# A change to a kernel

A Trainium2 kernel in Tile for eight cores. Each change is traced through the code before it is run; then its result is given, and at the end why.

## The inputs

From the reference program:

~~~python
D_MODEL = 1024
BATCH = 1
SEQ = 512
DEPTH = 1
DEC_BATCH = 1
DEC_SEQ = 512
PAST_LEN = 128
D_RNN = 1280
LRU_BLOCKS = 16
LRU_BW = D_RNN // LRU_BLOCKS
LRU_C = 8.0
LRU_CONV = 4
ATT_GROUPS = ((128, 1), (512, 4), (2048, 16))
N_GROUPS = len(ATT_GROUPS)
HEADS_PER_GROUP = 8
HEAD_DIM = 64
ATT_COLS = N_GROUPS * HEADS_PER_GROUP * HEAD_DIM
ATT_OUT = HEADS_PER_GROUP * HEAD_DIM
ROT_DIM = HEAD_DIM // 4
ROPE_THETA = 500000.0
D_FF = 3 * D_MODEL
FFN_CONV = 3
EPS = 1e-6
NEG = -1e30
IN_COLS = 2 * D_RNN + 3 * ATT_COLS + 2 * D_MODEL
kernel_name = 'hybrid_rglru_dilated_attn_encoder'
_drawn_inputs = setup_float32
def setup_float32(seed: int = 0) -> dict:
    key = jax.random.key(0)
    ks = jax.random.split(key, 24)
    f32 = jnp.float32
    nrm = lambda k, s, sc: jax.random.normal(k, s, f32) * sc
    u = jax.random.uniform(ks[9], (DEPTH, 2, D_RNN), f32, minval=0.9, maxval=0.999)
    a0 = u ** (1.0 / LRU_C)
    lam = jnp.log(a0) - jnp.log1p(-a0)
    return {
        'x_prompt': nrm(ks[0], (BATCH, SEQ, D_MODEL), 1.0),
        'x_sample': nrm(ks[1], (DEC_BATCH, DEC_SEQ, D_MODEL), 1.0),
        'norm1_g': 1.0 + nrm(ks[2], (DEPTH, D_MODEL), 0.02),
        'w_in': nrm(ks[3], (DEPTH, D_MODEL, IN_COLS), D_MODEL ** -0.5),
        'lru_conv_w': nrm(ks[4], (DEPTH, LRU_CONV, D_RNN), LRU_CONV ** -0.5),
        'lru_conv_b': nrm(ks[5], (DEPTH, D_RNN), 0.02),
        'lru_wa': nrm(ks[6], (DEPTH, 2, LRU_BLOCKS, LRU_BW, LRU_BW), LRU_BW ** -0.5),
        'lru_ba': nrm(ks[7], (DEPTH, 2, D_RNN), 0.02),
        'lru_wx': nrm(ks[8], (DEPTH, 2, LRU_BLOCKS, LRU_BW, LRU_BW), LRU_BW ** -0.5),
        'lru_bx': nrm(ks[10], (DEPTH, 2, D_RNN), 0.02),
        'lru_lambda': lam,
        'w_lru_out': nrm(ks[11], (DEPTH, D_RNN, D_MODEL), D_RNN ** -0.5),
        'q_norm_g': 1.0 + nrm(ks[12], (DEPTH, N_GROUPS, HEAD_DIM), 0.02),
        'k_norm_g': 1.0 + nrm(ks[13], (DEPTH, N_GROUPS, HEAD_DIM), 0.02),
        'w_att_out': nrm(ks[14], (DEPTH, ATT_OUT, D_MODEL), ATT_OUT ** -0.5),
        'w_o': nrm(ks[15], (DEPTH, D_MODEL, D_MODEL), D_MODEL ** -0.5),
        'norm2_g': 1.0 + nrm(ks[16], (DEPTH, D_MODEL), 0.02),
        'w_up': nrm(ks[17], (DEPTH, D_MODEL, 2 * D_FF), D_MODEL ** -0.5),
        'ffn_conv_w': nrm(ks[18], (DEPTH, FFN_CONV, D_FF), FFN_CONV ** -0.5),
        'ffn_conv_b': nrm(ks[19], (DEPTH, D_FF), 0.02),
        'w_down': nrm(ks[20], (DEPTH, D_FF, D_MODEL), D_FF ** -0.5),
    }
def setup_float32(seed=0):
    import zlib
    import numpy as np
    out = dict(_drawn_inputs(seed))
    spreads = {}
    factors = {'norm1_g': 5.418,
     'lru_ba': 21.409,
     'lru_bx': 8.0,
     'q_norm_g': 8.0,
     'k_norm_g': 8.0,
     'norm2_g': 14.489,
     'ffn_conv_b': 21.005}
    for name, (base, spread) in spreads.items():
        noise = np.random.default_rng([zlib.crc32(name.encode()), seed]).standard_normal(out[name].shape)
        drawn = base * np.exp(spread * noise) if base else spread * noise
        out[name] = __import__('jax').numpy.asarray(drawn.astype(out[name].dtype))
    for name, factor in factors.items():
        out[name] = (out[name] * factor).astype(out[name].dtype)
    return out
def setup_inputs():
    return {k: jnp.asarray(v).astype(jnp.bfloat16) for k, v in setup_float32(0).items()}
~~~

## The kernel

This version passes the check below.

~~~python
import contextlib
import ml_dtypes
import numpy as np
import concourse.bass as bass
import concourse.tile as tile
from concourse import mybir
from concourse.kernels.custom_comms.operand import DstId, remote_transfer
from concourse.libnrt import PhysicalAddress, logical_to_physical_core_id
from concourse.replica_groups import get_dma_mask_from_physical
BF = mybir.dt.bfloat16
F32 = mybir.dt.float32
I32 = mybir.dt.int32
ACT = mybir.ActivationFunctionType
ALU = mybir.AluOpType
AX = mybir.AxisListType
D = 1024
S = 512
DR = 1280
W = 130
NEG = -1e30
NQ = 4
CQ = 1024 // NQ
EPS = 1e-6
def input_shard_spec():
    return {}
def _consts():
    bf = ml_dtypes.bfloat16
    ident = np.eye(128, dtype=np.float32)
    mask = np.zeros((128, 4, 512), np.float32)
    for t in range(4):
        for m in range(128):
            r, i = divmod(m, 32)
            q = 128 * t + 4 * i + r
            key = 128 * t - 64 + np.arange(256)
            mask[m, t, :256] = np.where((key >= 0) & (key < S) & (np.abs(q - key) <= 64), 0, NEG)
            j = np.arange(128)
            mask[m, t, 256:384] = np.where(np.abs(32 * t + i - j) <= 64, 0, NEG)
            mask[m, t, 384:512] = np.where((32 * t + i - j) % 4 == 0, 0, NEG)
    res = np.zeros((128, W), np.float32)
    res[np.arange(128), np.arange(128) + 1] = 2.0
    edge = np.zeros((128, W), np.float32)
    edge[[0, 2], 0] = 2.0
    edge[[1, 3], W - 1] = 2.0
    pos = np.arange(S, dtype=np.float64)
    inv = 500000.0 ** (-np.arange(0, 16, 2, dtype=np.float64) / 16)
    ang = (pos[:, None] * inv[None, :]).reshape(4, 128, 8).transpose(1, 0, 2)
    cos = np.concatenate([np.cos(ang)] * 2, -1).astype(np.float32)
    sin = np.concatenate([-np.sin(ang), np.sin(ang)], -1).astype(np.float32)
    packed = np.concatenate([ident, res, edge, mask.reshape(128, -1)], 1).astype(bf)
    trig = np.stack([cos, sin], 1).reshape(128, 128).astype(np.float32)
    return packed, trig
def _split_engines(src, dsts):
    free = [get_dma_mask_from_physical(src, d) for d in dsts]
    left, masks = 0xFFFF, [0] * len(dsts)
    per = 16 // len(dsts)
    for i in sorted(range(len(dsts)), key=lambda k: bin(free[k]).count("1")):
        mine = [e for e in range(16) if (free[i] & left) >> e & 1][:per]
        assert len(mine) == per
        masks[i] = sum(1 << e for e in mine)
        left &= ~masks[i]
    return masks
def _place(arm):
    rank = arm.logical % 8
    first = arm.logical - rank
    phys = [logical_to_physical_core_id(first + r, arm.node_id_4, trn_type="TRN2") for r in range(8)]
    return rank, phys
def kernel(tc, ins, outs):
    nc = tc.nc
    es = contextlib.ExitStack()
    with es:
        _body(tc, nc, ins, outs, es)
def _body(tc, nc, ins, outs, es):
    packed_np, trig_np = _consts()
    packed_d = nc.inline_tensor(packed_np, name="k_packed")
    trig_d = nc.inline_tensor(trig_np, name="k_trig")
    def ids(engine):
        p = engine.partition_id()
        return p, p % 4
    sp_pid, sp_j = ids(nc.sync)
    po_pid, po_j = ids(nc.gpsimd)
    ac_pid, ac_j = ids(nc.scalar)
    ve_pid, ve_j = ids(nc.vector)
    batch = {"a": ac_pid // 4, "v": ve_pid // 4, "p": po_pid // 4}
    xp, xs = ins["x_prompt"][0], ins["x_sample"][0]
    w_in = ins["w_in"][0].rearrange("(k p) c -> p k c", p=128)
    w_up = ins["w_up"][0].rearrange("(k p) c -> p k c", p=128)
    w_o = ins["w_o"][0].rearrange("(k p) c -> p k c", p=128)
    w_dn = ins["w_down"][0].rearrange("(f p) c -> p f c", p=128)
    cst = es.enter_context(tc.sbuf_pool(name="cst", bufs=1))
    wpool = es.enter_context(tc.sbuf_pool(name="wpool", bufs=16))
    xch = es.enter_context(tc.sbuf_pool(name="xch", bufs=1))
    ps = es.enter_context(tc.psum_pool(name="ps", bufs=1))
    def bank(tag, bufs, shape, dt=F32):
        return ps.tile(shape, dt, tag=tag, bufs=bufs, name=tag)
    ident_t = cst.tile([128, 128], BF, name="ident_t")
    ident = ident_t[:]
    packed = cst.tile([128, 2 * W + 2048], BF, name="packed")
    resid = packed[:, 0:W]
    edge = packed[:, W : 2 * W]
    masks = packed[:, 2 * W :].rearrange("p (t c) -> p t c", t=4)
    trig = cst.tile([128, 2, 4, 16], F32, name="trig")
    ones = cst.tile([128, 128], BF, name="ones")
    p64 = cst.tile([61, 64], BF, name="p64")
    p128 = cst.tile([104, 128], BF, name="p128")
    p8 = cst.tile([8, 128], BF, name="p8")
    pg = cst.tile([128, 8], F32, name="pg")
    pl = cst.tile([128, 5, 3], F32, name="pl")
    pb = cst.tile([128, 3, 5], F32, name="pb")
    sp = cst.tile([128, 5], F32, name="sp")
    spa = cst.tile([128, 5], F32, name="spa")
    spw = cst.tile([128, 5], F32, name="spw")
    ii = cst.tile([128, 64], BF, name="ii")
    gs = cst.tile([128, 3], F32, name="gs")
    pc = cst.tile([128, 104], F32, name="pc")
    xh4 = cst.tile([4, D], BF, name="xh4")
    epst = cst.tile([128, 1], F32, name="epst")
    xo = cst.tile([128, 8, W], BF, name="xo")
    xown = cst.tile([128, D], BF, name="xown")
    stgL = xch.tile([128, 4, 2, W], BF, name="stgL")
    stgM = xch.tile([64, 4, W], BF, name="stgM")
    stgA = xch.tile([128, 4, W], BF, name="stgA")
    rcvL = xch.tile([128, 4, 2, W], BF, name="rcvL")
    rcvM = xch.tile([128, 2, W], BF, name="rcvM")
    tg = xch.tile([128, 2, 8, W], BF, name="tg")
    rcvA = xch.tile([128, 4, W], BF, name="rcvA")
    yall = nc.dram_tensor("yall", [NQ, 8, 128, D // NQ], BF)
    ny = []
    ccs = contextlib.ExitStack()
    cc = ccs.enter_context(
        tc.collective(replica_groups=[list(range(8))], shared_outs=[rcvL[:], rcvM[:], rcvA[:], yall[:]], sems=2 + NQ)
    )
    p1 = contextlib.ExitStack()
    pa = contextlib.ExitStack()
    pha = pa.enter_context(tc.sbuf_pool(name="pha", bufs=1, side="right"))
    ph1 = p1.enter_context(tc.sbuf_pool(name="ph1", bufs=1))
    tmp = p1.enter_context(tc.sbuf_pool(name="tmp", bufs=2))
    X = ph1.tile([128, 4, 2, D], BF, tag="X", name="X")
    xnT = pha.tile([128, 8, 640], BF, name="xnT")
    def wtile():
        return wpool.tile([128, 3072], BF, tag="w", name="w")
    def ld(dst, src):
        return nc.sync.dma_start(out=dst, in_=src)
    P, V, A, T = nc.gpsimd, nc.vector, nc.scalar, nc.tensor
    wab = ph1.tile([128, 3, 2, 640], BF, tag="wab", name="wab")
    tc.keep_in_program_order(V.memset(epst[:], EPS))
    tc.keep_in_program_order(V.memset(ones[:], 1.0))
    warm = bank("S", 2, [128, 512])
    for _ in range(48):
        T.matmul(warm[:, 0:128], ones[:], ones[:], start=True, stop=True)
    dummy = cst.tile([128, 1], F32, name="dummy")
    A.activation(dummy[:], epst[:], ACT.Sqrt)
    tc.keep_in_program_order(V.memset(wab[:].rearrange("p a b c -> p (a b c)"), 0.0))
    V.memset(xh4[:], 0.0)
    P.dma_start(out=ident, in_=packed_d[:, 0:128])
    P.dma_start(out=p8[:], in_=ins["norm1_g"][0].rearrange("(r c) -> r c", c=128))
    for t in range(4):
        for b, src in ((0, xp), (1, xs)):
            c = (sp_pid < 4) if b == 0 else (ac_pid >= 4)
            (nc.sync, A)[b].dma_start(out=X[:, t, b, :], in_=src[128 * t : 128 * t + 128, :], cond=c)
    o320 = po_j * 320
    P.dma_start(
        out=p64[0:20, :],
        in_=ins["lru_conv_w"][0][:, bass.ds(o320, 320)].rearrange("v (b c) -> v b c", c=64),
    )
    P.dma_start(out=p64[20:25, :], in_=ins["lru_conv_b"][0][bass.ds(o320, 320)].rearrange("(b c) -> b c", c=64))
    for i, nm in enumerate(("lru_ba", "lru_bx", "lru_lambda")):
        P.dma_start(
            out=p64[25 + 10 * i : 35 + 10 * i, :],
            in_=ins[nm][0][:, bass.ds(o320, 320)].rearrange("v (b c) -> v b c", c=64),
        )
    P.dma_start(out=p64[55:58, :], in_=ins["q_norm_g"][0])
    P.dma_start(out=p64[58:61, :], in_=ins["k_norm_g"][0])
    wl = [wtile()[:, 0:2560].rearrange("p (k c) -> p k c", k=4) for _ in range(2)]
    for h in range(2):
        ks = slice(4 * h, 4 * h + 4)
        ld(wl[h][:, :, 0:320], w_in[:, ks, bass.ds(sp_j * 320, 320)])
        ld(wl[h][:, :, 320:384], w_in[:, ks, bass.ds(sp_j * 320 + (DR + 256), 64)])
        ld(wl[h][:, :, 384:640], w_in[:, ks, bass.ds(sp_j * 320 + DR, 256)])
    wab_loads = []
    for wi, nm in enumerate(("lru_wa", "lru_wx")):
        for b in range(4):
            for r0, r1 in ((0, 80), (0, 48), (0, 80), (0, 16))[b : b + 1] + {1: ((48, 80),), 3: ((16, 80),)}.get(b, ()):
                for c0, c1 in (((0, 80),), ((0, 80),), ((0, 80),), ((0, 16), (16, 80)))[b]:
                    g, c = 80 * b + r0, 80 * b + c0
                    if c < 256:
                        dst = wab[:, g // 128, wi, 0:512].rearrange("p (d c) -> p d c", d=2)[:, :, c : c + c1 - c0]
                    else:
                        dst = wab[:, g // 128, wi, 512:640].rearrange("p (d c) -> p d c", d=2)
                    wab_loads.append(
                        (
                            dst[g % 128 : g % 128 + r1 - r0],
                            ins[nm][0][:, bass.ds(sp_j * 4 + b, 1), r0:r1, c0:c1].rearrange("d o r c -> r (d o) c"),
                        )
                    )
    grow = pha.tile([128, 2, 3, 2, 16], F32, name="grow")
    growb = pha.tile([128, 2, 3, 16], BF, name="growb")
    for i, nm in enumerate(("q_norm_g", "k_norm_g")):
        P.dma_start(out=growb[:, i], in_=ins[nm][0][None, :, 0:16].to_broadcast([128, 3, 16]))
    P.dma_start(out=trig[:], in_=trig_d[:, :].rearrange("p (a t c) -> p a t c", a=2, t=4))
    P.dma_start(out=packed[:], in_=packed_d[:, 128:])
    wqk = [wtile()[:].rearrange("p (k c) -> p k c", k=4) for _ in range(2)]
    for h in range(2):
        for i in range(6):
            ld(
                wqk[h][:, :, 128 * i : 128 * i + 128],
                w_in[:, 4 * h : 4 * h + 4, bass.ds(sp_j * 128 + (2 * DR + 512 * i), 128)],
            )
            for _ in range(2):
                if wab_loads:
                    ld(*wab_loads.pop(0))
    wv = wtile()[:].rearrange("p (k c) -> p k c", k=8)
    for i in range(3):
        ld(wv[:, :, 128 * i : 128 * i + 128], w_in[:, :, bass.ds(sp_j * 128 + (2 * DR + 512 * (i + 6)), 128)])
    GB = [(0, 3), (3, 3), (6, 2)]
    wg = []
    for b0, n in GB:
        for ab in range(2):
            t = wtile()[:].rearrange("p (k c) -> p k c", k=8)
            c0 = 7168 + 1024 * ab + 128 * b0
            ld(t[:, :, 0 : 128 * n], w_in[:, :, c0 : c0 + 128 * n])
            wg.append(t)
    for b, src in ((0, xp), (1, xs)):
        for side in range(2):
            off = (po_j * 128 + 511) % 512 if side == 0 else (po_j * 128 + 128) % 512
            lo, hi = (4 * b + 1, 4 * b + 4) if side == 0 else (4 * b, 4 * b + 3)
            cnd = (po_pid + 8 - lo) % 8 < (hi - lo)
            P.dma_start(out=xh4[2 * b + side : 2 * b + side + 1, :], in_=src[bass.ds(off, 1), :], cond=cnd)
    P.dma_start(out=p128[0:8, :], in_=ins["norm2_g"][0].rearrange("(r c) -> r c", c=128))
    P.dma_start(out=p128[8:80, :], in_=ins["ffn_conv_w"][0].rearrange("j (f c) -> j f c", c=128))
    P.dma_start(out=p128[80:104, :], in_=ins["ffn_conv_b"][0].rearrange("(f c) -> f c", c=128))
    lot = [wtile()[:].rearrange("p (b c) -> p b c", b=3) for _ in range(5)]
    def loa(i):
        return lot[i // 3][:, i % 3, :]
    wlr = ins["w_lru_out"][0]
    for i in range(8):
        r = 320 * (i // 2) + 128 * (i % 2)
        ld(loa(i), wlr[r : r + 128, :])
    for i in range(4):
        r = 320 * i + 256
        ld(loa(8 + i // 2)[64 * (i % 2) : 64 * (i % 2) + 64, :], wlr[r : r + 64, :])
    for i in range(4):
        ld(loa(10 + i), ins["w_att_out"][0][128 * i : 128 * i + 128, :])
    wo = []
    for b0, n in GB:
        t = wtile()[:].rearrange("p (k c) -> p k c", k=8)
        ld(t[:, :, 0 : 128 * n], w_o[:, :, 128 * b0 : 128 * (b0 + n)])
        wo.append(t)
    ffn = [[None] * 3 for _ in range(8)]
    ffn_next = iter([(i, q) for i in range(8) for q in range(3)])
    recent = []
    def load_ffn(n, pool, after=None, paced=False):
        for _ in range(n):
            i, q = next(ffn_next)
            t = pool.tile([128, 3072], BF, tag="w", name="w")
            if q < 2:
                v = t[:].rearrange("p (k c) -> p k c", k=8)
                c0 = 3072 * q + 384 * i
                d = ld(v, w_up[:, :, c0 : c0 + 384])
            else:
                v = t[:].rearrange("p (b c) -> p b c", b=3)
                d = ld(v, w_dn[:, 3 * i : 3 * i + 3, :])
            for dep in (after, recent[-2] if len(recent) > 1 and paced else None):
                if dep is not None:
                    tc.add_manual_dep(
                        d.ins,
                        dep.ins.name,
                        mybir.DependencyInfo(mybir.DependencyClass.Sync, mybir.DependencyReason.DATA),
                        reason="keeps the DMA queue short for the exchanges",
                    )
            after = None
            recent.append(d)
            ffn[i][q] = v
    load_ffn(2, wpool)
    V.memset(stgL[:, 0, :, 0:1], 0.0)
    V.memset(stgL[:, 3, :, 129:130], 0.0)
    V.memset(stgM[:, 0, 0:1], 0.0)
    V.memset(stgM[:, 3, 129:130], 0.0)
    V.memset(stgA[:, 0, 0:1], 0.0)
    V.memset(stgA[:, 3, 129:130], 0.0)
    V.memset(xnT[:, :, 0:64], 0.0)
    V.memset(xnT[:, :, 576:640], 0.0)
    pt0 = bank("tp", 1, [128, 8], BF)
    T.transpose(pt0[:], p8[:], ident[0:8, 0:8])
    V.tensor_copy(pg[:], pt0[:])
    V.tensor_tensor(ii[:], ident[:, 0:64], ident[:, 64:128], ALU.add)
    xns, rss = [], []
    xnB = tmp.tile([128, 5, 512], BF, tag="wsq", bufs=1, name="xnB")
    for t in range(4):
        if t < 2:
            xn = tmp.tile([128, D], BF, tag="a", bufs=2, name="xn")[:]
        else:
            xn = xnB[:, 2 * t - 4 : 2 * t - 2, :].rearrange("p a c -> p (a c)")
        ssq = tmp.tile([128, 1], F32, name="ssq")
        rs = tmp.tile([128, 1], F32, name="rs", bufs=4)
        xa = X[:, t, bass.ds(batch["a"], 1), :].rearrange("p o c -> p (o c)")
        tc.keep_in_program_order(A.activation(xn, xa, ACT.Square, accum_out=ssq[:]))
        tc.keep_in_program_order(A.activation(rs[:], ssq[:], ACT.Sqrt, scale=1.0 / D, bias=epst[:]))
        V.reciprocal(rs[:], rs[:])
        xns.append(xn)
        rss.append(rs)
    for t in range(4):
        xn = xns[t]
        xv = X[:, t, bass.ds(batch["v"], 1), :].rearrange("p o c -> p (o c)")
        V.tensor_scalar(xn, xv, rss[t][:], None, ALU.mult)
        tp = bank(("tp", "g2")[t % 2], 1, [128, 8, 128], BF)
        for k in range(8):
            T.transpose(tp[:, k, :], xn[:, 128 * k : 128 * k + 128], ident)
        cols = slice(64 + 128 * t, 192 + 128 * t)
        nv = 8 if t == 0 else 4
        V.tensor_tensor(
            xnT[:, 0:nv, cols], tp[:, 0:nv], pg[:, 0:nv][:, :, None].to_broadcast([128, nv, 128]), ALU.mult
        )
        for k in range(nv, 8):
            A.activation(xnT[:, k, cols], tp[:, k], ACT.Copy, scale=pg[:, k : k + 1])
    xtT = xnT[:, :, 64:576]
    P.tensor_copy(
        xown[:], X[:, bass.ds(po_j, 1), bass.ds(batch["p"], 1), :].rearrange("p a b c -> p (a b c)")
    )
    pt = bank("tp", 1, [128, 64], BF)
    T.transpose(pt[0:64, 0:61], p64[:], ident[0:61, 0:61])
    T.transpose(pt[64:128, 0:61], p64[:], ident[0:61, 0:61])
    V.memset(pl[:], 0.0)
    ptc = pt[:, 0:25].rearrange("p (v b) -> p v b", b=5)
    V.tensor_copy(pl[0:64], ptc[0:64, :, 0:5:2])
    V.tensor_copy(pl[64:128, :, 0:2], ptc[64:128, :, 1:5:2])
    V.tensor_copy(pl[64:128, :, 2:3], ptc[64:128, :, 4:5])
    ptb = pt[:, 25:55].rearrange("p (k d b) -> p k b d", k=3, d=2)
    for h in range(2):
        hp = slice(64 * h, 64 * h + 64)
        V.tensor_copy(pb[hp, :, 0:4].rearrange("p k (t d) -> p k t d", t=2), ptb[hp, :, h : h + 3 : 2, :])
        V.tensor_copy(pb[hp, :, 4], ptb[hp, :, 4, h])
    qkg = cst.tile([128, 6], F32, name="qkg")
    V.tensor_copy(qkg[:], pt[:, 55:61])
    V.scalar_tensor_tensor(gs[:], qkg[:, 0:3], 0.125, qkg[:, 3:6], ALU.mult, ALU.mult)
    V.memset(gs[0:16, :], 0.125)
    V.memset(gs[64:80, :], 0.125)
    dg = pha.tile([128, 4, 3, 128], BF, name="dg")
    for j in range(4):
        for t in range(2):
            V.tensor_scalar(dg[:, j, t, :], ident, pl[:, j, t : t + 1], None, ALU.mult)
        for h in range(2):
            V.tensor_scalar(
                dg[0:64, j, 2, 64 * h : 64 * h + 64], ident[0:64, 0:64], pl[0:64, j, 2:3], None, ALU.mult
            )
    P.tensor_copy(grow[:, :, :, 0, :], growb[:])
    P.tensor_copy(grow[:, :, :, 1, :], growb[:])
    ropec = pha.tile([128, 4, 12, 16], BF, name="ropec")
    ropes = pha.tile([128, 4, 12, 16], BF, name="ropes")
    g12 = grow[:].rearrange("p a g h c -> p (a g h) c")
    for t in range(4):
        P.tensor_tensor(ropec[:, t], trig[:, 0, t][:, None, :].to_broadcast([128, 12, 16]), g12, ALU.mult)
        P.tensor_tensor(
            ropes[:, t, :, 0:8], trig[:, 1, t, 0:8][:, None, :].to_broadcast([128, 12, 8]), g12[:, :, 8:16], ALU.mult
        )
        P.tensor_tensor(
            ropes[:, t, :, 8:16], trig[:, 1, t, 8:16][:, None, :].to_broadcast([128, 12, 8]), g12[:, :, 0:8], ALU.mult
        )
    P.tensor_copy(xo[:], xnT[:, :, bass.ds(po_j * 128 + 63, W)])
    def proj(lhs, n, parts=1):
        m = bank("mm", 2, [128, 512])
        for h in range(parts):
            cs = slice(512 // parts * h, 512 // parts * (h + 1))
            for k in range(8):
                T.matmul(m[0:n, cs], lhs(k), xtT[:, k, cs], start=k == 0, stop=k == 7)
        return m
    xl = [pha.tile([128, 515], BF, name=f"xl{t}") for t in range(3)]
    xc = [pha.tile([128, 512], BF, name=f"xc{t}") for t in range(3)]
    gt = [ph1.tile([128, 512], BF, name=f"gt{t}") for t in range(3)]
    NP = [128, 128, 64]
    graw = tmp.tile([64, 512], BF, bufs=1, name="graw")
    for t in range(3):
        V.memset(xl[t][:, 0:2], 0.0)
        V.memset(xl[t][:, 514:515], 0.0)
    for t in range(3):
        m = proj(lambda k: wl[k // 4][:, k % 4, 128 * t : 128 * t + 128], 128, 2)
        n = NP[t]
        A.copy(xl[t][0:n, 2:514], m[0:n])
        if t == 0:
            A.activation(sp[:], pb[:, 2, :], ACT.Softplus, scale=-1.0)
            V.tensor_scalar(spa[:], sp[:], -8.0, None, ALU.mult)
            V.tensor_scalar(spw[:], sp[:], 4.0, None, ALU.mult)
        if t == 2:
            A.copy(graw[:], m[64:128])
    for t in range(3):
        n = NP[t]
        m = bank("mm", 2, [128, 512])
        for j in range(4):
            T.matmul(m[:], dg[0:n, j, t, :], xl[t][0:n, j : j + 512], start=j == 0, stop=j == 3)
        A.activation(xc[t][:], m[:], ACT.Identity, bias=pl[:, 4, t : t + 1])
    QS = [(0, 0), (0, 1), (1, 0), (1, 1), (2, 0)]
    pairs = {0: (0, 1), 1: (0, 1, 2), 2: (1, 2)}
    wsq = tmp.tile([128, 5, 512], BF, tag="wsq", bufs=1, name="wsq")
    shared = ph1.tile([128, 4096], F32, tag="X", name="shared")
    ra_ = shared[:, 0:2560].rearrange("p (q c) -> p q c", q=5)
    raws = shared[:, 2560:4096].bitcast(BF).rearrange("p (t a c) -> p t a c", t=4, c=64)
    rr, vv = [], []
    for q, (t, d) in enumerate(QS):
        col = 256 * d + 128 * t if t < 2 else 512
        for wi in range(2):
            m = bank("mm", 2, [128, 512])
            src = pairs[t]
            for i, ti in enumerate(src):
                kk = NP[ti]
                T.matmul(
                    m[:], wab[0:kk, ti, wi, col : col + 128], xc[ti][0:kk], start=i == 0, stop=i == len(src) - 1
                )
            z = ra_[:, q] if wi == 0 else tmp.tile([128, 512], BF, tag="v", bufs=5, name="z")[:]
            tc.keep_in_program_order(A.activation(z, m[:], ACT.Sigmoid, bias=pb[:, wi, q : q + 1]))
            (rr, vv)[wi].append(z)
        P.tensor_tensor(vv[q], vv[q], xc[t][:], ALU.mult)
        tc.keep_in_program_order(A.activation(wsq[:, q], rr[q], ACT.Tanh, scale=spw[:, q : q + 1]))
    def send(pieces, sem):
        for arm in tc.SwitchCoreId([mybir.EngineType.Pool], n=256):
            rank, phys = _place(arm)
            j, g4 = rank % 4, rank - rank % 4
            peers = phys[g4 : g4 + 4]
            masks = _split_engines(arm.pa.phys, peers)
            transfers = []
            for d in range(4):
                pa = PhysicalAddress.from_phys(peers[d])
                engines = [e for e in range(16) if masks[d] >> e & 1]
                for src, dst, ne in pieces(j, d):
                    mine, engines = engines[:ne], engines[ne:]
                    transfers.append(
                        remote_transfer(
                            dst_ids=[DstId(rid=pa.rid, pnc=pa.pnc)],
                            dma_engine_mask=sum(1 << e for e in mine),
                            remote_sem=sem.sem,
                            src=src,
                            dst=dst,
                        )
                    )
            cc.remote_dma_fused(transfers)
    qkv = ph1.tile([128, 3840], BF, tag="wab", name="qkv")
    QT = qkv[:, 0:1536].rearrange("p (g c) -> p g c", g=3)
    KT = qkv[:, 1536:2560].rearrange("p (g c) -> p g c", g=2)
    V12 = qkv[:, 2560:3584].rearrange("p (r c) -> p r c", r=4)
    K0 = ph1.tile([128, 640], BF, name="K0")
    V0 = ph1.tile([128, 5, 128], BF, name="V0")
    V.memset(K0[:, 0:64], 0.0)
    V.memset(K0[:, 576:640], 0.0)
    ss = tmp.tile([128, 4, 12], F32, bufs=1, name="ss")
    yq = tmp.tile([128, 4, 12], F32, bufs=1, name="yq")
    def qk_proj(t):
        raw = raws[:, t]
        sqq = pha.tile([128, 12, 64], BF, tag="sqq", bufs=1, name="sqq")
        for qk in range(2):
            m = bank("S", 2, [128, 512])
            for k in range(8):
                T.matmul(
                    m[:, 0:384],
                    xtT[:, k, 128 * t : 128 * t + 128],
                    wqk[k // 4][:, k % 4, 384 * qk : 384 * qk + 384],
                    start=k == 0,
                    stop=k == 7,
                )
            rw = raw[:, 6 * qk : 6 * qk + 6]
            V.tensor_copy(rw, m[:, 0:384].rearrange("p (a c) -> p a c", c=64))
            V.tensor_tensor(sqq[:, 6 * qk : 6 * qk + 6], rw, rw, ALU.mult)
        V.tensor_reduce(ss[:, t], sqq[:], AX.X, ALU.add)
        ra = pha.tile([128, 12, 16], F32, tag="ra", bufs=1, name="ra")
        rb = pha.tile([128, 12, 16], F32, tag="rb", bufs=1, name="rb")
        P.tensor_tensor(ra[:], raw[:, :, 0:16], ropec[:, t], ALU.mult)
        P.tensor_tensor(rb[:, :, 0:8], raw[:, :, 8:16], ropes[:, t, :, 0:8], ALU.mult)
        P.tensor_tensor(rb[:, :, 8:16], raw[:, :, 0:8], ropes[:, t, :, 8:16], ALU.mult)
        P.tensor_tensor(raw[:, :, 0:16], ra[:], rb[:], ALU.add)
    def pin(i):
        return tc.keep_in_program_order(i)
    qns, tps = {}, {}
    def qk_norm(t):
        qn = qns[t] = pha.tile([128, 12, 64], BF, tag="qn", bufs=3, name="qn")
        pin(V.tensor_tensor(qn[:], raws[:, t], yq[:, t][:, :, None].to_broadcast([128, 12, 64]), ALU.mult))
    def qk_turn(t):
        tp = tps[t] = bank(("tp", "g2")[t % 2], 1, [128, 6, 128], BF)
        for i in range(6):
            pin(T.transpose(tp[:, i, :], qns[t][:, 2 * i : 2 * i + 2, :].rearrange("p a c -> p (a c)"), ident))
        A.copy(K0[:, 64 + 128 * t : 192 + 128 * t], tp[:, 3])
        A.copy(KT[:, :, 128 * t : 128 * t + 128], tp[:, 4:6])
    def q_out(t):
        pin(
            V.tensor_tensor(
                QT[:, :, 128 * t : 128 * t + 128].rearrange("p a (r i) -> p a i r", r=4),
                tps[t][:, 0:3].rearrange("p a (i r) -> p a i r", r=4),
                gs[:][:, :, None, None].to_broadcast([128, 3, 32, 4]),
                ALU.mult,
            )
        )
    for t in range(4):
        qk_proj(t)
    def rms(t):
        return pin(A.activation(yq[:, t], ss[:, t], ACT.Sqrt, scale=1.0 / 64, bias=epst[:]))
    def inv(t):
        pin(V.reciprocal(yq[:, t], yq[:, t]))
    def wroot(t):
        qs = slice(2 * t, min(2 * t + 2, 5))
        pin(A.activation(wsq[:, qs], wsq[:, qs], ACT.Sqrt))
    for q in range(5):
        pin(A.activation(rr[q], rr[q], ACT.Exp, scale=spa[:, q : q + 1]))
    rms(0)
    rms(1)
    wroot(0)
    rms(2)
    wroot(1)
    wroot(2)
    last_sqrt = rms(3)
    def v_near(s):
        m = bank(("T", "O")[s % 2], 1, [128, 512])
        for k in range(8):
            pin(
                T.matmul(
                    m[:, 0:128], xnT[:, k, 128 * s : 128 * s + 128], wv[:, k, 0:128], start=k == 0, stop=k == 7
                )
            )
        A.copy(V0[:, s, :], m[:, 0:128])
    def v_far(r):
        m = bank(("g2", "O")[(r + 1) % 2], 1, [128, 512])
        for k in range(8):
            pin(T.matmul(m[:, 0:256], xtT[:, k, r:512:4], wv[:, k, 128:384], start=k == 0, stop=k == 7))
        A.copy(V12[:, r, :], m[:, 0:256])
    order = mybir.DependencyInfo(mybir.DependencyClass.NoSync, mybir.DependencyReason.DATA)
    def gelu(out, src):
        tc.add_manual_dep(
            A.activation(out, src, ACT.Gelu_apprx_tanh).ins, last_sqrt.ins.name, order, reason="table order"
        )
    def lru_gate(t):
        m = bank("mm", 2, [128, 512])
        for k in range(8):
            pin(
                T.matmul(
                    m[:], wl[k // 4][:, k % 4, 384 + 128 * t : 512 + 128 * t], xtT[:, k, :], start=k == 0, stop=k == 7
                )
            )
        gelu(gt[t][:], m[:])
    for t in range(3):
        inv(t)
    qk_norm(0)
    qk_norm(1)
    lru_gate(0)
    v_near(0)
    v_near(1)
    qk_turn(0)
    q_out(0)
    inv(3)
    qk_norm(2)
    gelu(gt[2][0:64], graw[:])
    lru_gate(1)
    qk_turn(1)
    qk_norm(3)
    q_out(1)
    v_near(2)
    qk_turn(2)
    pin(V.tensor_tensor(vv[0], vv[0], wsq[:, 0], ALU.mult))
    q_out(2)
    v_near(3)
    qk_turn(3)
    pin(V.scalar_tensor_tensor(wsq[:, 0], rr[0], 1.0, vv[0], ALU.add, ALU.mult))
    q_out(3)
    v_near(4)
    for q in range(1, 5):
        P.tensor_tensor(vv[q], vv[q], wsq[:, q], ALU.mult)
        av = pha.tile([128, 512], F32, tag="av", bufs=1, name="av")
        P.tensor_tensor(av[:], rr[q], vv[q], ALU.mult)
        P.tensor_tensor(wsq[:, q], av[:], vv[q], ALU.add)
    units = [(t, h) for t in range(4) for h in range(2)]
    ls, Pms, PTs = {}, {}, {}
    def scores(n):
        t, h = units[n]
        hp = slice(64 * h, 64 * h + 64)
        Sb = bank("S", 2, [128, 512])
        pin(
            T.matmul(
                Sb[:, 0:256], QT[hp, 0, 128 * t : 128 * t + 128], K0[hp, 128 * t : 128 * t + 256], start=True, stop=True
            )
        )
        for g in range(2):
            for r in range(4):
                pin(
                    T.matmul(
                        Sb[32 * r : 32 * r + 32, 256 + 128 * g : 384 + 128 * g],
                        QT[hp, 1 + g, 128 * t + 32 * r : 128 * t + 32 * r + 32],
                        KT[hp, g, r:512:4],
                        start=True,
                        stop=True,
                        skip_group_check=True,
                    )
                )
        Sm = tmp.tile([128, 512], F32, tag="a", bufs=2, name="Sm")
        mx = tmp.tile([128, 1], F32, tag="mx", name="mx")
        pin(
            V.tensor_tensor_reduce(
                out=Sm[:],
                in0=Sb[:],
                in1=masks[:, t],
                scale=-1.0,
                scalar=3e38,
                op0=ALU.add,
                op1=ALU.min,
                accum_out=mx[:],
            )
        )
        Pm = Pms[n] = tmp.tile([128, 512], BF, tag="Pm", bufs=3, name="Pm")
        if h == 0:
            ls[t] = tmp.tile([128, 2], F32, tag="l", bufs=3, name="l")
        A.activation(Pm[:], Sm[:], ACT.Exp, bias=mx[:], scale=-1.0, accum_out=ls[t][:, h : h + 1])
    def turn(n):
        Tb = bank(("T", "tp")[n % 2], 1, [128, 512], BF)
        for b in range(4):
            pin(T.transpose(Tb[:, 128 * b : 128 * b + 128], Pms[n][:, 128 * b : 128 * b + 128], ident))
        PT = PTs[n] = tmp.tile([128, 4, 128], BF, tag="PT", bufs=3, name="PT")
        A.copy(PT[:].rearrange("p b c -> p (b c)"), Tb[:])
    def attend(n):
        t, h = units[n]
        hp = slice(64 * h, 64 * h + 64)
        if h == 0:
            Os[t] = bank(("O", "g2")[t % 2], 1, [128, 128])
        O, PT = Os[t], PTs[n]
        for i in range(2):
            pin(T.matmul(O[:, hp], PT[:, i, :], V0[:, t + i, hp], start=i == 0, stop=False, skip_group_check=True))
        for g in range(2):
            for r in range(4):
                pin(
                    T.matmul(
                        O[32 * r : 32 * r + 32, hp],
                        PT[:, 2 + g, 32 * r : 32 * r + 32],
                        V12[:, r, 128 * g + 64 * h : 128 * g + 64 * h + 64],
                        start=False,
                        stop=g == 1,
                        skip_group_check=True,
                    )
                )
    Ons, Os = {}, {}
    def settle(t):
        rl = tmp.tile([128, 2], F32, tag="rl", name="rl")
        pin(V.reciprocal(rl[:], ls[t][:]))
        On = Ons[t] = tmp.tile([128, 2, 64], BF, tag="On", name="On")
        pin(
            V.tensor_tensor(
                On[:],
                Os[t][:].rearrange("p (h c) -> p h c", h=2),
                rl[:][:, :, None].to_broadcast([128, 2, 64]),
                ALU.mult,
            )
        )
    def settle_out(t):
        turned = bank("tp", 1, [128, 128])
        pin(
            T.matmul(
                turned[:],
                Ons[t][:].rearrange("p h c -> p (h c)"),
                ident.rearrange("p (r i) -> p i r", r=4),
                start=True,
                stop=True,
            )
        )
        A.copy(stgA[:, t, 1:129], turned[:])
    def gate_blocks():
        for gi, (b0, n) in enumerate(GB):
            for ab in range(2):
                m = bank("mm", 2, [128, 3, W])
                for b in range(n):
                    for k in range(8):
                        pin(
                            T.matmul(
                                m[:, b, :],
                                wg[2 * gi + ab][:, k, 128 * b : 128 * b + 128],
                                xo[:, k, :],
                                start=k == 0,
                                stop=k == 7,
                            )
                        )
                    if b == n - 1:
                        A.activation(tg[:, ab, b0 : b0 + n, :], m[:, 0:n], ACT.Tanh, scale=0.5)
                    yield
    gates = gate_blocks()
    hs = []
    def scan(q, ways):
        t = QS[q][0]
        a, u = rr[q], wsq[:, q]
        if len(hs) <= q:
            hs.append(tmp.tile([128, 512], BF, tag="h", bufs=3, name=f"h{q}"))
        h = hs[q]
        for d in ways:
            lo, hi = (0, 128) if t < 2 else (64 * d, 64 * d + 64)
            f = slice(None) if d == 0 else slice(None, None, -1)
            pin(V.tensor_tensor_scan(h[lo:hi, f], a[lo:hi, f], u[lo:hi, f], 0.0, ALU.mult, ALU.add))
        if t < 2 and QS[q][1] == 1:
            P.tensor_tensor(hs[q - 1][:], hs[q - 1][:], h[:], ALU.add)
            stage(t, hs[q - 1])
    def stage(t, hsum):
        n = NP[t]
        st = stgL[:, :, t] if t < 2 else stgM[:]
        e = P if t < 2 else V
        i = e.tensor_tensor(
            st[0:n, :, 1:129],
            hsum[0:n].rearrange("p (s c) -> p s c", s=4),
            gt[t][0:n].rearrange("p (s c) -> p s c", s=4),
            ALU.mult,
        )
        if t == 2:
            pin(i)
        e.tensor_copy(st[0:n, 1:4, 0], st[0:n, 0:3, 128])
        e.tensor_copy(st[0:n, 0:3, 129], st[0:n, 1:4, 1])
    scores(0)
    scan(0, (0,))
    scores(1)
    scan(1, (1,))
    v_far(0)
    turn(0)
    v_far(1)
    scores(2)
    scan(2, (0,))
    turn(1)
    v_far(2)
    scores(3)
    v_far(3)
    pa.close()
    w1 = es.enter_context(tc.sbuf_pool(name="w1", bufs=4, reuse_waits="tile", side="right"))
    load_ffn(4, w1, None, True)
    load_ffn(3, wpool, None, True)
    scans = {0: (3, (1,)), 1: (4, (0,)), 2: (4, (1,))}
    for n in range(9):
        if n < 8:
            attend(n)
        if n < 4:
            scores(n + 4)
        if n % 2 == 1:
            settle(n // 2)
        if n in scans:
            scan(*scans[n])
        if n < 6:
            turn(n + 2)
        if n == 5:
            hsum = bank("mm", 2, [128, 512])
            pin(T.matmul(hsum[0:64], ii[:], hs[4][:], start=True, stop=True))
            stage(2, hsum)
        next(gates)
        if n >= 2 and n % 2 == 0:
            settle_out(n // 2 - 1)
    V.tensor_copy(stgA[:, 1:4, 0], stgA[:, 0:3, 128])
    V.tensor_copy(stgA[:, 0:3, 129], stgA[:, 1:4, 1])
    for _ in gates:
        pass
    pt2 = bank("tp", 1, [128, 104], BF)
    T.transpose(pt2[:], p128[:], ident[0:104, 0:104])
    V.tensor_copy(pc[:], pt2[:])
    def pieces_l(j, d):
        return [
            (stgL[:, d].rearrange("p t c -> p (t c)"), rcvL[:, j].rearrange("p t c -> p (t c)"), 3),
            (stgM[:, d], rcvM[64 * (j % 2) : 64 * (j % 2) + 64, j // 2], 1),
        ]
    send(pieces_l, cc.sems[0])
    cc.wait_inc(cc.sems[0], 16, acquire=[rcvL[:], rcvM[:]])
    send(lambda j, d: [(stgA[:, d], rcvA[:, j], 4)], cc.sems[1])
    sent = P.memset(dummy[:], 0.0)
    cc.wait_inc(cc.sems[1], 16, acquire=[rcvA[:]])
    p1.close()
    w2 = es.enter_context(tc.sbuf_pool(name="w2", bufs=4, reuse_waits="tile"))
    p2 = es.enter_context(tc.sbuf_pool(name="ph2", bufs=1, reuse_waits="tile"))
    t2p = es.enter_context(tc.sbuf_pool(name="t2p", bufs=2, reuse_waits="tile"))
    load_ffn(3, wpool, sent)
    load_ffn(4, w2)
    load_ffn(8, wpool)
    mT = p2.tile([128, 8, W], BF, name="mT")
    ma = []
    for gi, (b0, n) in enumerate(GB):
        m = bank("mm", 2, [128, 3, W])
        for b in range(n):
            for i in range(10):
                T.matmul(
                    m[:, b, :],
                    loa(i)[:, 128 * (b0 + b) : 128 * (b0 + b) + 128],
                    rcvL[:, i // 2, i % 2, :] if i < 8 else rcvM[:, i - 8, :],
                    start=i == 0,
                    stop=i == 9,
                )
        x = t2p.tile([128, 3, W], F32, tag="ma", bufs=3, name="ma")
        V.scalar_tensor_tensor(x[:, 0:n], tg[:, 0, b0 : b0 + n, :], 1.0, m[:, 0:n], ALU.add, ALU.mult)
        ma.append(x)
    for gi, (b0, n) in enumerate(GB):
        m = bank("mm", 2, [128, 3, W])
        for b in range(n):
            for d in range(4):
                T.matmul(
                    m[:, b, :],
                    loa(10 + d)[:, 128 * (b0 + b) : 128 * (b0 + b) + 128],
                    rcvA[:, d, :],
                    start=d == 0,
                    stop=d == 3,
                )
        x = t2p.tile([128, 3, W], F32, tag="mb", name="mb")
        V.scalar_tensor_tensor(x[:, 0:n], tg[:, 1, b0 : b0 + n, :], 1.0, m[:, 0:n], ALU.add, ALU.mult)
        V.tensor_tensor(mT[:, b0 : b0 + n, :], ma[gi][:, 0:n], x[:, 0:n], ALU.add)
    x1b = p2.tile([128, 8, W], BF, name="x1b")
    x1g = p2.tile([128, 8, W], BF, name="x1g")
    sq2 = p2.tile([128, 8, W], BF, name="sq2")
    for gi, (b0, n) in enumerate(GB):
        m = bank("S", 2, [128, 3, W])
        for b in range(n):
            c = 128 * (b0 + b)
            wt, wc = wo[gi], 128 * b
            T.matmul(m[:, b, :], xown[:, c : c + 128], resid, start=True, stop=False)
            T.matmul(
                m[:, b, 0 : W : W - 1], xh4[:, c : c + 128], edge[0:4, 0 : W : W - 1], start=False, stop=False
            )
            for k in range(8):
                T.matmul(m[:, b, :], wt[:, k, wc : wc + 128], mT[:, k, :], start=False, stop=k == 7)
        A.activation(x1b[:, b0 : b0 + n, :], m[:, 0:n], ACT.Copy, scale=0.5)
        A.activation(sq2[:, b0 : b0 + n, :], m[:, 0:n], ACT.Square, scale=0.5)
        V.scalar_tensor_tensor(
            x1g[:, b0 : b0 + n, :],
            m[:, 0:n],
            0.5,
            pc[:, b0 : b0 + n][:, :, None].to_broadcast([128, n, W]),
            ALU.mult,
            ALU.mult,
        )
    ms = bank("g2", 1, [128, 512])
    for b in range(8):
        T.matmul(ms[:, 0:W], ones[:], sq2[:, b, :], start=b == 0, stop=b == 7)
    rsb = p2.tile([128, W], F32, name="rsb")
    A.activation(rsb[:], ms[:, 0:W], ACT.Sqrt, scale=1.0 / D, bias=epst[:])
    V.reciprocal(rsb[:], rsb[:])
    mt = bank("O", 1, [128, 1])
    for b in range(8):
        T.matmul(mt[:], sq2[:, b, 1:129], ones[:, 0:1], start=b == 0, stop=b == 7)
    rst = p2.tile([128, 1], F32, name="rst")
    A.activation(rst[:], mt[:], ACT.Sqrt, scale=1.0 / D, bias=epst[:])
    V.reciprocal(rst[:], rst[:])
    x1t = p2.tile([128, D], BF, name="x1t")
    tp = bank("tp", 1, [128, 8, 128], BF)
    for b in range(8):
        T.transpose(tp[:, b, :], x1b[:, b, 1:129], ident)
    V.tensor_copy(x1t[:], tp[:].rearrange("p b c -> p (b c)"))
    act = p2.tile([128, 24, 128], BF, name="act")
    dn = [bank(b, 1, [128, CQ]) for b in ("O", "T", "g2", "tp")]
    def pe(*args, **kw):
        tc.keep_in_program_order(T.matmul(*args, **kw))
    def up(i):
        mg = bank("mm", 2, [128, 3, W])
        mv = bank("S", 2, [128, 3, W])
        for b in range(3):
            for k in range(8):
                pe(mg[:, b, :], ffn[i][0][:, k, 128 * b : 128 * b + 128], x1g[:, k, :], start=k == 0, stop=k == 7)
        for b in range(3):
            for k in range(8):
                pe(
                    mv[:, b, 0:128],
                    ffn[i][1][:, k, 128 * b : 128 * b + 128],
                    x1g[:, k, 1:129],
                    start=k == 0,
                    stop=k == 7,
                )
        gg = t2p.tile([128, 3, W], BF, tag="gg", name="gg")
        V.tensor_tensor(gg[:], mg[:], rsb[:][:, None, :].to_broadcast([128, 3, W]), ALU.mult)
        ge = t2p.tile([128, 3, 128], BF, tag="ge", name="ge")
        for b in range(3):
            f = 3 * i + b
            c1 = t2p.tile([128, 128], F32, tag="c1", bufs=3, name="c1")
            A.activation(c1[:], gg[:, b, 0:128], ACT.Identity, scale=pc[:, 8 + f : 9 + f], bias=pc[:, 80 + f : 81 + f])
            V.scalar_tensor_tensor(c1[:], gg[:, b, 1:129], pc[:, 32 + f : 33 + f], c1[:], ALU.mult, ALU.add)
            V.scalar_tensor_tensor(c1[:], gg[:, b, 2:130], pc[:, 56 + f : 57 + f], c1[:], ALU.mult, ALU.add)
            A.activation(ge[:, b, :], c1[:], ACT.Gelu_apprx_tanh)
        V.tensor_tensor(act[:, 3 * i : 3 * i + 3, :], ge[:], mv[:, :, 0:128], ALU.mult)
    def down(q, lo, hi):
        for f in range(lo, hi):
            pe(
                dn[q][:],
                act[:, f, :],
                ffn[f // 3][2][:, f % 3, CQ * q : CQ * q + CQ],
                start=f == 0,
                stop=f == 23,
            )
    up(0)
    up(1)
    for i in range(2, 8):
        up(i)
        down(0, 3 * i - 6, 3 * i - 3)
    down(0, 18, 21)
    down(1, 0, 21)
    down(2, 0, 6)
    down(0, 21, 24)
    down(1, 21, 24)
    down(2, 6, 24)
    down(3, 0, 24)
    ysb = p2.tile([128, NQ, CQ], BF, name="ysb")
    for q in range(NQ):
        V.scalar_tensor_tensor(ysb[:, q], dn[q][:], rst[:], x1t[:, CQ * q : CQ * q + CQ], ALU.mult, ALU.add)
        for arm in tc.SwitchCoreId([mybir.EngineType.Pool], n=256):
            rank, phys = _place(arm)
            pa = PhysicalAddress.from_phys(phys[0])
            cc.remote_dma_fused(
                [
                    remote_transfer(
                        dst_ids=[DstId(rid=pa.rid, pnc=pa.pnc)],
                        dma_engine_mask=get_dma_mask_from_physical(arm.pa.phys, phys[0]),
                        remote_sem=cc.sems[2 + q].sem,
                        src=ysb[:, q],
                        dst=yall[q, rank],
                    )
                ]
            )
            if rank == 0:
                inc = sum(bin(get_dma_mask_from_physical(p, phys[0])).count("1") for p in phys)
                cc.wait_inc(cc.sems[2 + q], inc, acquire=[yall[q]])
        for b in range(2):
            (nc.sync, nc.scalar)[b].dma_start(
                out=outs[b][0][:, CQ * q : CQ * q + CQ].rearrange("(r p) c -> r p c", p=128),
                in_=yall[q, 4 * b : 4 * b + 4],
                cond=(sp_pid, ac_pid)[b] < 1,
            )
    ccs.close()
~~~

## The check

Each version is built for the chip and then run in the instruction-level simulator with its race detector on. The run must end, and the outputs must be finite and agree with the reference within bounds. A version can fail by a data race, a semaphore race, a deadlock, NaN or inf, wrong values, a read of memory that it has not written, or a refusal by the build. The simulator fills memory that was never written with NaN and refuses most reads of bytes that still belong to an earlier tile. Tile gives a tile its slot at its first write; tiles of one tag take their slots in the order in which the code first writes them, while other ready work may be reordered; a deadlock over slots is found when the kernel is built.

## Change 1, to the kernel above

~~~diff
--- before.py
+++ after.py
@@ -151,12 +151,12 @@
     A.activation(dummy[:], epst[:], ACT.Sqrt)
     tc.keep_in_program_order(V.memset(wab[:].rearrange("p a b c -> p (a b c)"), 0.0))
     V.memset(xh4[:], 0.0)
-    P.dma_start(out=ident, in_=packed_d[:, 0:128])
-    P.dma_start(out=p8[:], in_=ins["norm1_g"][0].rearrange("(r c) -> r c", c=128))
+    A.dma_start(out=ident, in_=packed_d[:, 0:128])
+    A.dma_start(out=p8[:], in_=ins["norm1_g"][0].rearrange("(r c) -> r c", c=128))
     for t in range(4):
         for b, src in ((0, xp), (1, xs)):
-            c = (sp_pid < 4) if b == 0 else (ac_pid >= 4)
-            (nc.sync, A)[b].dma_start(out=X[:, t, b, :], in_=src[128 * t : 128 * t + 128, :], cond=c)
+            c = (sp_pid < 4) if b == 0 else (sp_pid >= 4)
+            nc.sync.dma_start(out=X[:, t, b, :], in_=src[128 * t : 128 * t + 128, :], cond=c)
     o320 = po_j * 320
     P.dma_start(
         out=p64[0:20, :],
@@ -175,7 +175,6 @@
         ks = slice(4 * h, 4 * h + 4)
         ld(wl[h][:, :, 0:320], w_in[:, ks, bass.ds(sp_j * 320, 320)])
         ld(wl[h][:, :, 320:384], w_in[:, ks, bass.ds(sp_j * 320 + (DR + 256), 64)])
-        ld(wl[h][:, :, 384:640], w_in[:, ks, bass.ds(sp_j * 320 + DR, 256)])
     wab_loads = []
     for wi, nm in enumerate(("lru_wa", "lru_wx")):
         for b in range(4):
@@ -208,6 +207,8 @@
             for _ in range(2):
                 if wab_loads:
                     ld(*wab_loads.pop(0))
+    for h in range(2):
+        ld(wl[h][:, :, 384:640], w_in[:, 4 * h : 4 * h + 4, bass.ds(sp_j * 320 + DR, 256)])
     wv = wtile()[:].rearrange("p (k c) -> p k c", k=8)
     for i in range(3):
         ld(wv[:, :, 128 * i : 128 * i + 128], w_in[:, :, bass.ds(sp_j * 128 + (2 * DR + 512 * (i + 6)), 128)])
@@ -246,7 +247,11 @@
         ld(t[:, :, 0 : 128 * n], w_o[:, :, 128 * b0 : 128 * (b0 + n)])
         wo.append(t)
     ffn = [[None] * 3 for _ in range(8)]
-    ffn_next = iter([(i, q) for i in range(8) for q in range(3)])
+    ffn_next = iter(
+        [(i, q) for i in range(5) for q in range(3)]
+        + [(i, q) for i in range(5, 8) for q in range(2)]
+        + [(i, 2) for i in range(5, 8)]
+    )
     recent = []
     def load_ffn(n, pool, after=None, paced=False):
         for _ in range(n):
@@ -279,10 +284,6 @@
     V.memset(stgA[:, 3, 129:130], 0.0)
     V.memset(xnT[:, :, 0:64], 0.0)
     V.memset(xnT[:, :, 576:640], 0.0)
-    pt0 = bank("tp", 1, [128, 8], BF)
-    T.transpose(pt0[:], p8[:], ident[0:8, 0:8])
-    V.tensor_copy(pg[:], pt0[:])
-    V.tensor_tensor(ii[:], ident[:, 0:64], ident[:, 64:128], ALU.add)
     xns, rss = [], []
     xnB = tmp.tile([128, 5, 512], BF, tag="wsq", bufs=1, name="xnB")
     for t in range(4):
@@ -290,28 +291,66 @@
             xn = tmp.tile([128, D], BF, tag="a", bufs=2, name="xn")[:]
         else:
             xn = xnB[:, 2 * t - 4 : 2 * t - 2, :].rearrange("p a c -> p (a c)")
-        ssq = tmp.tile([128, 1], F32, name="ssq")
-        rs = tmp.tile([128, 1], F32, name="rs", bufs=4)
-        xa = X[:, t, bass.ds(batch["a"], 1), :].rearrange("p o c -> p (o c)")
-        tc.keep_in_program_order(A.activation(xn, xa, ACT.Square, accum_out=ssq[:]))
-        tc.keep_in_program_order(A.activation(rs[:], ssq[:], ACT.Sqrt, scale=1.0 / D, bias=epst[:]))
-        V.reciprocal(rs[:], rs[:])
         xns.append(xn)
-        rss.append(rs)
-    for t in range(4):
-        xn = xns[t]
-        xv = X[:, t, bass.ds(batch["v"], 1), :].rearrange("p o c -> p (o c)")
-        V.tensor_scalar(xn, xv, rss[t][:], None, ALU.mult)
+        rss.append(tmp.tile([128, 1], F32, name="rs", bufs=4))
+    def x_of(t, e):
+        return X[:, t, bass.ds(batch[e], 1), :].rearrange("p o c -> p (o c)")
+    def now(i):
+        return tc.keep_in_program_order(i)
+    def x_rms(t):
+        now(A.activation(rss[t][:], rss[t][:], ACT.Sqrt, scale=1.0 / D, bias=epst[:]))
+    def x_sq(t):
+        if t == 1:
+            now(
+                V.tensor_tensor_reduce(
+                    out=xns[t],
+                    in0=x_of(t, "v"),
+                    in1=x_of(t, "v"),
+                    scale=1.0,
+                    scalar=0.0,
+                    op0=ALU.mult,
+                    op1=ALU.add,
+                    accum_out=rss[t][:],
+                )
+            )
+        else:
+            now(A.activation(xns[t], x_of(t, "a"), ACT.Square, accum_out=rss[t][:]))
+    def x_norm(t):
+        now(V.reciprocal(rss[t][:], rss[t][:]))
+        now(V.tensor_scalar(xns[t], x_of(t, "v"), rss[t][:], None, ALU.mult))
+    def x_turn(t):
         tp = bank(("tp", "g2")[t % 2], 1, [128, 8, 128], BF)
         for k in range(8):
-            T.transpose(tp[:, k, :], xn[:, 128 * k : 128 * k + 128], ident)
+            now(T.transpose(tp[:, k, :], xns[t][:, 128 * k : 128 * k + 128], ident))
         cols = slice(64 + 128 * t, 192 + 128 * t)
         nv = 8 if t == 0 else 4
-        V.tensor_tensor(
-            xnT[:, 0:nv, cols], tp[:, 0:nv], pg[:, 0:nv][:, :, None].to_broadcast([128, nv, 128]), ALU.mult
+        now(
+            V.tensor_tensor(
+                xnT[:, 0:nv, cols], tp[:, 0:nv], pg[:, 0:nv][:, :, None].to_broadcast([128, nv, 128]), ALU.mult
+            )
         )
         for k in range(nv, 8):
             A.activation(xnT[:, k, cols], tp[:, k], ACT.Copy, scale=pg[:, k : k + 1])
+    x_sq(0)
+    x_rms(0)
+    x_sq(2)
+    x_sq(1)
+    x_rms(1)
+    x_rms(2)
+    x_sq(3)
+    x_rms(3)
+    x_norm(0)
+    pt0 = bank("S", 2, [128, 8], BF)
+    T.transpose(pt0[:], p8[:], ident[0:8, 0:8])
+    V.tensor_copy(pg[:], pt0[:])
+    x_norm(1)
+    x_turn(0)
+    x_norm(2)
+    x_turn(1)
+    x_norm(3)
+    x_turn(2)
+    x_turn(3)
+    V.tensor_tensor(ii[:], ident[:, 0:64], ident[:, 64:128], ALU.add)
     xtT = xnT[:, :, 64:576]
     P.tensor_copy(
         xown[:], X[:, bass.ds(po_j, 1), bass.ds(batch["p"], 1), :].rearrange("p a b c -> p (a b c)")
@@ -334,14 +373,9 @@
     V.scalar_tensor_tensor(gs[:], qkg[:, 0:3], 0.125, qkg[:, 3:6], ALU.mult, ALU.mult)
     V.memset(gs[0:16, :], 0.125)
     V.memset(gs[64:80, :], 0.125)
-    dg = pha.tile([128, 4, 3, 128], BF, name="dg")
+    dg = pha.tile([128, 4, 128], BF, name="dg")
     for j in range(4):
-        for t in range(2):
-            V.tensor_scalar(dg[:, j, t, :], ident, pl[:, j, t : t + 1], None, ALU.mult)
-        for h in range(2):
-            V.tensor_scalar(
-                dg[0:64, j, 2, 64 * h : 64 * h + 64], ident[0:64, 0:64], pl[0:64, j, 2:3], None, ALU.mult
-            )
+        V.tensor_scalar(dg[:, j, :], ident, pl[:, j, 0:1], None, ALU.mult)
     P.tensor_copy(grow[:, :, :, 0, :], growb[:])
     P.tensor_copy(grow[:, :, :, 1, :], growb[:])
     ropec = pha.tile([128, 4, 12, 16], BF, name="ropec")
@@ -381,12 +415,21 @@
             V.tensor_scalar(spw[:], sp[:], 4.0, None, ALU.mult)
         if t == 2:
             A.copy(graw[:], m[64:128])
-    for t in range(3):
+    m = bank("mm", 2, [128, 512])
+    for j in range(4):
+        T.matmul(m[:], dg[:, j, :], xl[0][:, j : j + 512], start=j == 0, stop=j == 3)
+    A.activation(xc[0][:], m[:], ACT.Identity, bias=pl[:, 4, 0:1])
+    for t in (1, 2):
         n = NP[t]
-        m = bank("mm", 2, [128, 512])
-        for j in range(4):
-            T.matmul(m[:], dg[0:n, j, t, :], xl[t][0:n, j : j + 512], start=j == 0, stop=j == 3)
-        A.activation(xc[t][:], m[:], ACT.Identity, bias=pl[:, 4, t : t + 1])
+        acc = pha.tile([128, 512], F32, tag="av", bufs=1, name="acc")
+        now(V.tensor_scalar(acc[0:n], xl[t][0:n, 0:512], pl[0:n, 0, t : t + 1], pl[0:n, 4, t : t + 1], ALU.mult, ALU.add))
+        for j in range(1, 4):
+            dst = acc if j < 3 else xc[t]
+            now(
+                V.scalar_tensor_tensor(
+                    dst[0:n], xl[t][0:n, j : j + 512], pl[0:n, j, t : t + 1], acc[0:n], ALU.mult, ALU.add
+                )
+            )
     QS = [(0, 0), (0, 1), (1, 0), (1, 1), (2, 0)]
     pairs = {0: (0, 1), 1: (0, 1, 2), 2: (1, 2)}
     wsq = tmp.tile([128, 5, 512], BF, tag="wsq", bufs=1, name="wsq")
~~~

### Trace

1. The diff, hunk by hunk.
 - `ident` and `p8` loads move from the GpSimd queue to the ScalarE queue. All `X` loads go on sync, with conditions `sp_pid < 4` and `sp_pid >= 4`.
 - The loads of `wl[h][:, :, 384:640]` move behind the `wqk` loads.
 - `ffn_next` is reordered: w_down pieces for i = 5..7 come last.
 - `pt0` moves from bank tag "tp" to "S" and, with `pg` and `ii`, moves later.
 - The norm-1 loops become `x_sq`, `x_rms`, `x_norm`, `x_turn`; the square sum for t = 1 goes to VectorE; `ssq` disappears and `rss` holds the sum.
 - `dg` shrinks from [128, 4, 3, 128] to [128, 4, 128].
 - The convolution for t = 1, 2 moves from TensorE to VectorE, through `acc` (pha, tag "av", bufs 1) into `xc[t][0:n]`.

2. Are `ident`, `p8` and `X` still written before use, for every core? Core 2 satisfies `sp_pid < 4` and fills b = 0. Core 5 satisfies `sp_pid >= 4` and fills b = 1. `x_of` picks `pid // 4`, so 0 and 1 respectively, and `xown` picks the same half. The unwritten half is never selected. Both `ident` and `p8` are still written by one DMA each, and Tile generates the waits for their readers. Closed.

3. Does any matmul need the gate columns of `wl` before the moved load? `proj` for t = 0, 1, 2 reads columns 0:128, 128:256 and 256:384. Columns 0:320 and 320:384 keep their early loads. `lru_gate(0)` reads 384:512 and `lru_gate(1)` 512:640, both traced after the new load. The moved load precedes `wv` and the `wo` loads, of which the `wo` loads are the first to wait for a released slot, so no slot wait can block the sync queue ahead of it.

4. Does the reordered `ffn_next` still give 24 pieces, and do slots come free? 15 + 6 + 3 = 24, and the calls take 2 + 4 + 3 + 3 + 4 + 8 = 24. Before FFN, `wpool` hands out wl 2, wqk 2, wv 1, wg 6, lot 5, wo 3 = 19 tiles. FFN takes tiles 19 to 34 there, so with 16 slots the last one displaces tile 18, a `wo` tile. No FFN tile displaces another FFN tile. `ffn[i][q]` is indexed by the pair from the iterator, so consumers find their own piece. Closed.

5. Norm 1. In code order, VectorE's pinned list is square 1, norm 0, norm 1, multiply 0, norm 2, multiply 1, norm 3, multiply 2, multiply 3. ScalarE's is square 0, root 0, square 2, root 1, root 2, square 3, root 3. Root 1 needs VectorE's square 1, which needs only `X`. Norm 0 needs root 0. Nothing earlier in either list waits on something later. TensorE transposes of t = 0 need norm 0, and those of t = 2 need "tp" released by the multiply and ScalarE copies of t = 0, which need `pg`. The `pg` copy depends on `p8`, `ident` and a free "S" bank; "S" has two, and `warm` holds one. There is no cycle.

6. Are the four `rss` tiles and the sum legal? The tag has bufs 4, so first-write order 0, 2, 1, 3 still leaves each its own slot. `tensor_tensor_reduce` has multiply then add from 0.0 with two SBUF inputs starting at partition 0, and writes fp32 into `accum_out`. The root is taken in place. The value is the same sum of squares. Closed.

7. The convolution on VectorE. For t = 1, n = 128: tap 0 multiplies `xl[1][:, 0:512]` by `pl[:, 0, 1]` and adds the bias `pl[:, 4, 1]`; taps 1 and 2 update `acc`; tap 3 writes `xc[1][0:128]`, reading columns 3:515. The columns 0:2 and 514 are zeroed and 2:514 copied. Both pointer scalars are fp32, as the Trainium skill's page on VectorE requires of two in one instruction (same dtype). The "av" tag with one slot serves acc, acc, then four `av` tiles later in code order, each ended by its readers. Arithmetic agrees with the old matmuls plus bias for t = 1.

8. For t = 2, n = `NP[2]` = 64. Every tap runs on `[0:64]`, and the last one writes `xc[2][0:64]`. Which rows did the old code write? `dg[0:64, j, 2, 64 * h : 64 * h + 64]` for h = 0 and 1 put the 64-channel diagonal in both column halves. The matmul therefore gave 128 output rows, the second half repeating the first, and `A.activation(xc[t][:], ...)` wrote all 128. The new loop has no counterpart for rows 64:128.

9. Does anything read `xc[2][64:128]`? The gate matmuls take `xc[ti][0:kk]` with kk = 64 for ti = 2, so they do not. In the q loop, q = 4 has (t, d) = (2, 0), and `P.tensor_tensor(vv[q], vv[q], xc[t][:], ALU.mult)` takes all 128 partitions of `xc[2]`. Rows 64:128 are the backward direction of the third tile: `scan` takes `(64 * d, 64 * d + 64)` when t is 2.

10. Could another line fill those rows? `xc` tiles are named `xc0` to `xc2`, one tile each in `pha`, and their only writers are the ScalarE activation for `xc[0]` and the VectorE chain for `xc[1]` and `xc[2][0:n]`. No memset or copy touches `xc[2]`. `pha` is opened at the start on its own side, and it closes only after attention begins, so no earlier tile's data lies there legitimately. GpSimd core k serves partitions 16k to 16k+15, so cores 4 to 7 read bytes nobody wrote, on every core and schedule.

11. Where would it go? The fill is NaN, so `vv[4][64:128]` becomes NaN, then `wsq[:, 4]`, the backward scan, and `ii` sums it into `stgM` for the exchange. The read at the q = 4 multiply comes before any of that.

12. Weighing: slots, banks, norm order and weight loads close. The one fault is certain, not schedule dependent: the multiply for q = 4 reads 64 partitions of `xc[2]` never written. NaN in the output would be its later consequence. The forecast is a read of unwritten memory.

Verdict before the run: it reads memory that it has not written, or goes out of bounds (chance of passing: 3 in 100).

### Result

The version read memory that it had not written, or went out of bounds.

~~~text
concourse.bass_interp.WorkerFailure: Worker process crashed during simulation: 1 (exit code 1), 2 (exit code 1), 3 (exit code 1), 4 (exit code 1), 5 (exit code 1), 6 (exit code 1), 7 (exit code 1), 8 (exit code 1)
Worker 1 raised RuntimeError: Attempt to read data for sbuf tensor xc2_457 (id: 76) accessed memory that's partially uninitialized
(The other workers' errors are in this exception's `raised`, and on stderr.)
~~~

## Trying a fix

Steps 8 to 10 found this: all eight workers fail, and worker 1 names `xc2_457` (id 76), the tile `xc2`, as partly uninitialized. A repair must supply rows 64:128 as a repeat of rows 0:64, for which one ScalarE copy after the chain suffices.

~~~diff
--- before.py
+++ after.py
@@ -431,4 +431,5 @@
                 )
             )
+    A.copy(xc[2][64:128], xc[2][0:64])
     QS = [(0, 0), (0, 1), (1, 0), (1, 1), (2, 0)]
     pairs = {0: (0, 1), 1: (0, 1, 2), 2: (1, 2)}
~~~

The copy writes the 64 missing rows with the same channels that the old doubled diagonal produced, and Tile makes the `q = 4` multiply wait for it. It shifts partitions as `A.copy(graw[:], m[64:128])` already does, and takes no new slot. The copy depends only on the VectorE chain, so no cycle arises. What remains is a fault behind the first: rounding in the new convolution or norm, or a late slot or exchange problem that the stop hid. Chance of passing: 88 in 100.

The patched version passed the check.

The pass confirms that a repeat of the 64 computed rows is enough, with the other hunks left in place; the patched version was not run on a chip. The patch cures the fault and keeps both VectorE chains. It costs one more ScalarE instruction, for which the `q = 4` multiply waits. Another place for the repeat, not tried, is `xl[2][64:128, 2:514]`, filled from `m[0:64]`, with the taps then run on all 128 rows; `pl` already holds the same weights and bias in rows 64:128 for t = 2.

## Why change 1 failed

A tile may be read only where something has written it; the checker enforces this for most reads of SBUF bytes, this multiply's among them. Before the change, the doubled diagonal in `dg` made the matmul give 128 output rows, and the activation wrote them all. A chip would be harmed too (not run): leftover SBUF bytes would enter the backward scan on partitions 64 to 127, and then the exchanged `stgM`.

The trace in hindsight. The forecast was right, and for the real cause. Steps 8 to 10 decided it. Step 4's slot count holds: `wpool` gets 2 + 3 + 3 + 8 = 16 FFN tiles, numbers 19 to 34 counting from 0 for the first `wl`; tile 34 displaces tile 18, the last `wo`.

One clause of step 5 is false: there are no "ScalarE copies of t = 0", because `nv = 8 if t == 0 else 4` leaves `range(nv, 8)` empty for t = 0. The VectorE multiply alone releases that "tp" bank, and it needs `pg` too, so the step's conclusion stands. Step 5's claim of no cycle and step 7's slot reuse for "av" are borne out by the patched version, which passes with the norm order and both `acc` tiles kept as they were.

To carry over. When a computation moves from a matmul whose weights duplicate channels into other partitions to an elementwise chain over the real channels, check every later reader of the full tile for the rows that the duplication used to fill.
